# A change to a kernel

A Trainium2 kernel in raw Bass. Each change is traced through the code before it is run; then its result is given, and at the end why.

## The inputs

From the reference program:

~~~python
D_MODEL = 1024
BATCH = 1
SEQ = 256
DEPTH = 1
SSD_EXPAND = 2
D_INNER = SSD_EXPAND * D_MODEL
SSD_HEAD_DIM = 64
SSD_HEADS = D_INNER // SSD_HEAD_DIM
SSD_GROUPS = 8
SSD_STATE = 128
SSD_CONV = 5
SSD_CHUNK = 128
CONV_DIM = D_INNER + 2 * SSD_GROUPS * SSD_STATE
ATTN_HEAD_DIM = 64
ATTN_Q_HEADS = D_MODEL // ATTN_HEAD_DIM
ATTN_KV_HEADS = 4
ATTN_WIDTH = ATTN_Q_HEADS * ATTN_HEAD_DIM
KV_WIDTH = ATTN_KV_HEADS * ATTN_HEAD_DIM
WINDOW = 128
BLOCK = 128
N_BUCKETS = 32
MAX_DISTANCE = 128
D_FF = 4 * D_MODEL
EPS = 1e-6
IN_SPLITS = (D_INNER, CONV_DIM, 2 * SSD_HEADS, ATTN_WIDTH, KV_WIDTH, KV_WIDTH, 2 * D_MODEL)
N_IN = sum(IN_SPLITS)
GRID_W = 64
N_HEADS = 8
HEAD_DIM = 64
ATTN_WIDTH_2 = N_HEADS * HEAD_DIM
CONV_WIDTH = D_MODEL // 2
CONV_K = 3
WIN_ROWS_MAX = 8
WIN_COLS = 16
Q_COL_BLOCK = 16
KEY_COL_SPAN = 32
D_FF_2 = 4 * D_MODEL
NEG_INF = -1e30
PROJ_SPLITS = [ATTN_WIDTH_2, ATTN_WIDTH_2, ATTN_WIDTH_2, CONV_WIDTH, CONV_WIDTH, CONV_WIDTH, D_MODEL]
def setup_inputs(seed=0):
    out = dict(first_inputs(seed))
    for name, value in second_inputs(seed + 1).items():
        if name != "x":
            out[name + "_2"] = value
    return out
def setup_inputs(seed=0):
    import zlib
    import numpy as np
    out = dict(_drawn_inputs(seed))
    spreads = {}
    factors = {'attn_sink': 8.0,
     'norm1_g_2': 4.884,
     'q_norm_g_2': 64.0,
     'k_norm_g_2': 64.0,
     'norm2_g_2': 35.408,
     'rpb_2': 8.0}
    for name, (base, spread) in spreads.items():
        noise = np.random.default_rng([zlib.crc32(name.encode()), seed]).standard_normal(out[name].shape)
        drawn = base * np.exp(spread * noise) if base else spread * noise
        out[name] = __import__('jax').numpy.asarray(drawn.astype(out[name].dtype))
    for name, factor in factors.items():
        out[name] = (out[name] * factor).astype(out[name].dtype)
    return out
~~~

## The kernel

This version passes the check below. Parts that the changes do not touch are left out, as marked.

~~~python
import math
from contextlib import ExitStack
import concourse.bass as bass
from concourse import mybir
F32 = mybir.dt.float32
F32R = mybir.dt.float32r
I32 = mybir.dt.int32
ALU = mybir.AluOpType
ACT = mybir.ActivationFunctionType
AX_X = mybir.AxisListType.X
P = 128
TOK = 256
# ... lines 13 to 34 left out
GRID_W = 64
XROW2 = TOK + 2
RAW_RING = 3
SPLIT_RING = 3
# ... lines 39 to 44 left out
KV_COLS = 512 + 64
KV_TILES = 3
# ... lines 47 to 74 left out
PARAM_AT = {}
# ... lines 76 to 82 left out
TAPS_AT = {9: 0, 13: 1, 15: 2, 17: 3, 19: 4, 21: 5, 23: 6, 25: 7}
# ... lines 84 to 98 left out
    for name, first, form, count in STRETCHES:
        assert first == len(table)
        before = sum(row[0] == name for row in table)
# ... lines 102 to 110 left out
def build(nc, w_stream, w_kv, x_in, params_in, table_in, onehot_in, gate_bias_in, post_in, rpb_in,
# ... lines 112 to 114 left out
    with ctx:
# ... lines 116 to 126 left out
        def param(name):
            first, width = PARAM_AT[name]
# ... lines 129 to 155 left out
        row_scale = scratch("row_scale", [P, 3, 2])
# ... lines 157 to 238 left out
        ps = ctx.enter_context(nc.psum_tensor("ps", [P, 8, 512], F32))
        def sem(name):
            return ctx.enter_context(nc.semaphore(name))
        landed = [sem(f"piece_landed{i}") for i in range(RAW_RING)]
        hi_ready, lo_ready, piece_done = sem("hi_ready"), sem("lo_ready"), sem("piece_done")
        half_landed, half_lo = sem("half_landed"), sem("half_lo")
        quarter_hi = [sem(f"quarter_hi{i}") for i in range(2)]
        warm_ready = sem("warm_ready")
        filled = [sem(f"bank_filled{b}") for b in range(8)]
        drained = [sem(f"bank_drained{b}") for b in range(8)]
        act_chain, dve_chain = sem("act_chain"), sem("dve_chain")
        x_landed = [sem(f"x_landed{r}") for r in range(RT)]
        first_params_landed, params_landed, rel_landed = (
            sem("first_params_landed"), sem("params_landed"), sem("rel_landed"))
        row_one, rel_saved, bias1_landed = sem("row_one"), sem("rel_saved"), sem("bias1_landed")
        pads_zero, a_ready = sem("pads_zero"), sem("a_ready")
        ssq_ready, meansq_ready, root_ready = sem("ssq_ready"), sem("meansq_ready"), sem("root_ready")
        hn_ready, turned_hi, x_ready = sem("hn_ready"), sem("turned_hi"), sem("x_ready")
        dt_neg, dt_exp, adt_ready, state_scaled = sem("dt_neg"), sem("dt_exp"), sem("adt_ready"), sem("state_scaled")
        negmax_ready, exp_ready, prob_ready, ot_hi_ready = (
            sem("negmax_ready"), sem("exp_ready"), sem("prob_ready"), sem("ot_hi_ready"))
# ... lines 260 to 265 stand in the diff
        ndt_ready = sem("ndt_ready")
        decay_scaled, own_ready, x_state_ready = sem("decay_scaled"), sem("own_ready"), sem("x_state_ready")
        pool_chain = sem("pool_chain")
        adt_wide_ready, cum_hi_ready, tables_ready, cum_s_ready = (
            sem("adt_wide_ready"), sem("cum_hi_ready"), sem("tables_ready"), sem("cum_s_ready"))
        gated, gsq_ready, gmean_ready, groot_ready, y_normed = (
            sem("gated"), sem("gsq_ready"), sem("gmean_ready"), sem("groot_ready"), sem("y_normed"))
        gate_bias_landed, gate_bias_second, gate_bias_rest, gate_ready = (
            sem("gate_bias_landed"), sem("gate_bias_second"), sem("gate_bias_rest"), sem("gate_ready"))
        mixed_ready, post_landed = sem("mixed_ready"), sem("post_landed")
        lows_out, square_ready, ff_hi_ready, ff_ready = (
            sem("lows_out"), sem("square_ready"), sem("ff_hi_ready"), sem("ff_ready"))
        bias2_landed, bias2_masked = sem("bias2_landed"), sem("bias2_masked")
        hsum_ready, hmean_ready, hroot_ready, qk_normed = (
            sem("hsum_ready"), sem("hmean_ready"), sem("hroot_ready"), sem("qk_normed"))
        tap2_ready, conv2_ready, co_hi_ready, co_ready = (
            sem("tap2_ready"), sem("conv2_ready"), sem("co_hi_ready"), sem("co_ready"))
        scale_ready, wide_ready = sem("scale_ready"), sem("wide_ready")
        out_saved = sem("out_saved")
        uses, fills, where = [0] * 8, [0] * 8, {}
        def ready(eng, key):
            eng.wait_ge(*where[key][2])
        def emptied(eng, key):
            eng.wait_ge(drained[where[key][0]], where[key][1] + 1)
        def drain_of(key):
            return drained[where[key][0]], 1
# ... lines 292 to 295 left out
        def _(pe):
# ... lines 297 to 306 left out
            def three(o, act_hi, act_lo, hi, lo, weights_still, first, last):
                pairs = ([(hi, act_hi), (hi, act_lo), (lo, act_hi)] if weights_still
                         else [(act_hi, hi), (act_hi, lo), (act_lo, hi)])
                for n, (still, moving) in enumerate(pairs):
                    ins = pe.matmul(o, still, moving, start=first and n == 0, stop=last and n == 2,
                                    skip_group_check=True)
                return ins
# ... lines 314 to 321 left out
            def stream_hi_first(s):
                name, form, chunk, part, opens, closes = slots[s]
                hi, lo = w_hi[s % SPLIT_RING], w_lo[s % SPLIT_RING]
# ... lines 325 to 357 left out
                if form == "tok":
                    regions = [(h, True, ps[:, bank0 + h, :], slice(h * P, h * P + P), slice(0, 512))
                               for h in range(2)]
                else:
                    regions = [(h, i == 0, ps[:, bank0 + h, i * TOK:i * TOK + TOK], slice(0, TOK),
                                slice((2 * h + i) * P, (2 * h + i) * P + P)) for h in range(2) for i in range(2)]
                def product(o, act, w, kt, tokens, cols, first, last):
                    k, c = 4 * part + kt, slice(kt * 512 + cols.start, kt * 512 + cols.stop)
                    a, b = act[:, k, tokens], w[:, c]
                    return pe.matmul(o, a if form == "tok" else b, b if form == "tok" else a, start=first, stop=last,
                                     skip_group_check=True)
                for kt in range(4):
                    if kt % 2 == 0:
                        pe.wait_ge(turned_hi, turned_first + 2 * part + kt // 2 + 1)
                    for h, lead, o, tokens, cols in regions:
                        product(o, ht_hi, hi, kt, tokens, cols, opens and lead and kt == 0, False)
                        product(o, ht_hi, lo, kt, tokens, cols, False, False)
                emptied(pe, (key, 2 * part)), emptied(pe, (key, 2 * part + 1))
                for h, lead, o, tokens, cols in regions:
                    for kt in range(4):
                        ins = product(o, ht_lo, hi, kt, tokens, cols, False, closes and kt == 3)
# ... lines 379 to 384 left out
            def stream_crossed(s, between=None):
                name, part = slots[s][0], slots[s][3]
                a_hi, a_lo = gathered[name]
                pe.wait_ge(lo_ready, s + 2)
                for r in range(RT):
                    for n in range(2):
                        b = 2 * n + r
                        for t in range(2):
# ... lines 393 to 404 stand in the diff
                            ins.then_inc(*fill_of((name, n, r)))
                where[(name, 1, 1)][2] = (piece_done, s + 2)
            def stream_rows(s, bank0, norm, first_turned):
                name = slots[s][0]
                for r in range(RT):
                    claim((name, 0, r), bank0 + r)
                    tokens = slice(r * P, r * P + P)
                    for part in range(2):
                        pe.wait_ge(lo_ready, s + part + 1)
                        hi, lo = split_home(s + part)
                        pe.wait_ge(turned_hi, first_turned + 2 * r + part + 1)
                        for kt in range(4):
                            for m, w in enumerate((hi, lo)):
# ... lines 418 to 423 left out
                        for kt in range(4):
                            ins = pe.matmul(ps[:, bank0 + r, :], ht_lo[:, 4 * part + kt, tokens],
                                            hi[:, kt * 512:kt * 512 + 512], start=False, stop=part == 1 and kt == 3,
# ... lines 427 to 432 left out
            def stream_first(s):
                hi, lo = w_hi[s], w_lo[s]
# ... lines 435 to 471 left out
            def stream_wide(s, bank_of, together, between=None):
                name, form, chunk, part, opens, closes = slots[s]
                hi, lo = w_hi[s % SPLIT_RING], w_lo[s % SPLIT_RING]
                def cols(kt, i):
# ... lines 476 to 502 left out
            def stream_kv(s):
                part, opens, closes = slots[s][3:]
                hi, lo = w_hi[s % SPLIT_RING], w_lo[s % SPLIT_RING]
                tiles = tiles_of(part)
# ... lines 507 to 530 left out
            def stream(s, between=None, later=None):
                name, form, chunk, part, opens, closes = slots[s]
                hi, lo = w_hi[s % SPLIT_RING], w_lo[s % SPLIT_RING]
# ... lines 534 to 546 left out
                if form == "acc":
                    a_hi, a_lo = gathered[name]
                    tiles = [(n, r) for r in range(RT) for n in range(2)] if closes else \
                        [(n, r) for n in range(2) for r in range(RT)]
                    if name in hi_first and part == 0:
# ... lines 552 to 555 left out
                        for n, r in tiles:
                            for kt in range(2):
                                cols = slice(kt * 1024 + n * 512, kt * 1024 + n * 512 + 512)
# ... lines 559 to 562 left out
                        for n, r in tiles:
                            for kt in range(2):
                                cols = slice(kt * 1024 + n * 512, kt * 1024 + n * 512 + 512)
# ... lines 566 to 569 left out
                    for n, r in tiles:
# ... lines 571 to 573 left out
                        for kt in range(2):
                            k = 2 * part + kt
                            cols = slice(kt * 1024 + n * 512, kt * 1024 + n * 512 + 512)
# ... lines 577 to 733 left out
            def ssd_diagonal(g):
                claim(("y_turned", g), 4)
                pe.wait_ge(decay_scaled, 2 * (g + 1))
                for c in range(RT):
                    for pair_of in range(2):
                        for e in range(2):
                            h = 2 * pair_of + e
                            o = (2 * c + pair_of) * P
                            ins = pe.matmul(ps[e * HD:e * HD + HD, 4, o:o + P], xtok(c, g * GW + h * HD, HD),
                                            decay[g % 2][c][:, h, :], start=True, stop=True)
                ins.then_inc(*fill_of(("y_turned", g)))
# ... lines 745 to 785 left out
            def slot_middle(s):
# ... lines 787 to 804 left out
                        emptied(pe, ("v2", 0, 0)), emptied(pe, ("v2", 0, 1))
                    scores("a2", a, lambda h: qk2_t[:, 2 * (a % 2) + h, :],
                           lambda h: qk2_t[:, 4 + 2 * (a % 2) + h, :])
                if s in TURN_AT:
                    conv_turn(TURN_AT[s])
                if 0 <= s - 28 < GROUPS:
# ... lines 811 to 819 stand in the diff
            pe.wait_ge(warm_ready, 1)
            for _ in range(WARM):
                pe.matmul(ps[:, 3, :], warm[:, 0:P], warm[:, :], start=True, stop=True)
            pe.wait_ge(first_params_landed, 16)
            norm_turn(0, both_rows)
            for s in range(SLOTS):
# ... lines 826 to 834 left out
                if name in ("mo", "mo2"):
                    if name == "mo" and part < 2:
                        emptied(pe, ("ff0", 0)), emptied(pe, ("ff0", 1))
                    else:
                        pe.wait_ge(ff_ready, part - 1 + (part == 14) + (16 if name == "mo2" else 0))
# ... lines 840 to 908 left out
        def _(sp):
            for r in range(RT):
                sp.dma_start(x_first[:, r, :], x_in[r * P:r * P + P, :]).then_inc(x_landed[r], 16)
            sp.dma_start(params[:, 0:FIRST_PARAMS], params_in[:, 0:FIRST_PARAMS]).then_inc(first_params_landed, 16)
            for s in range(SLOTS):
                if s >= RAW_RING:
                    sp.wait_ge(lo_ready, s - RAW_RING + 1)
                if slots[s][0] == "kv":
                    first = KV_TILES * KV_COLS * slots[s][3]
                    sp.dma_start(raw[s % RAW_RING][:, 0:width(s)], w_kv[:, first:first + width(s)]
                                 ).then_inc(landed[s % RAW_RING], 16)
                elif s == 0:
                    for half, done in enumerate((half_landed, landed[0])):
                        sp.dma_start(raw[0][:, half * 1024:half * 1024 + 1024],
                                     bass.AP(tensor=w_stream.tensor, offset=half * P * 1024, ap=[[1024, P], [1, 1024]])
                                     ).then_inc(done, 16)
                else:
                    sp.dma_start(raw[s % RAW_RING][:, :], w_stream[piece_of[s]]).then_inc(
                        landed[s % RAW_RING], 16)
                if s == 1:
# ... lines 929 to 938 stand in the diff
            def link(ins):
                chain[0] += 1
                ins.then_inc(act_chain, 1)
                act.wait_ge(act_chain, chain[0])
            def split_hi(s):
                act.wait_ge(landed[s % RAW_RING], 16 * (s // RAW_RING + 1))
# ... lines 945 to 961 left out
            def take_root(count, rows=slice(0, RT)):
# ... lines 963 to 978 left out
            def post_squares(name, r, squared, count, between=None):
# ... lines 980 to 1013 left out
            def exps(a, logit, first, sink):
                act.wait_ge(negmax_ready, first + a + 1)
# ... lines 1016 to 1022 left out
            def decay_exps(g, c):
# ... lines 1024 to 1027 left out
                act.activation(decay[g % 2][c][:, :, :], ps[:, 5, :].rearrange("p (h l) -> p h l", h=PER_GROUP),
                               ACT.Exp).then_inc(*drain_of(key))
# ... lines 1030 to 1041 left out
            def prob_out(name, a, half, prob_t):
                key = (name + "p", a, half)
                ready(act, key)
                act.activation(prob_t[a % 2][:, :, 2 * half:2 * half + 2, :],
                               ps[:, 6 + half, :].rearrange("p (j h i) -> p j h i", j=2, h=2),
                               ACT.Copy).then_inc(*drain_of(key))
            def feed_forward(name, c):
                first = 8 * (name == "mi2") + c
                for half in range(2):
                    b = 4 * (c % 2) + 2 * half
                    ready(act, (name, c, 2 * half)), ready(act, (name, c, 2 * half + 1))
                    if c > 1 or name == "mi2":
                        act.wait_ge(ff_ready, 2 * first - 3 + half)
                    act.activation(ff_sum[half][:, :, :], ps[:, b:b + 2, TOK:2 * TOK],
                                   ACT.Copy).then_inc(lows_out, 1)
                for half in range(2):
                    act.wait_ge(square_ready, 2 * first + half - 1)
# ... lines 1059 to 1080 left out
            for s in range(SLOTS):
                if 0 <= s - 28 < GROUPS:
# ... lines 1083 to 1087 left out
                    act.activation(cb[:, :, :], ps[:, 7, 0:2 * P].rearrange("p (c l) -> p c l", c=2),
                                   ACT.Copy).then_inc(*drain_of(key))
# ... lines 1090 to 1104 left out
                if s == 0:
                    ready(act, "rel")
                    act.activation(rel_row[:, :], ps[0:Q_HEADS, 4, :], ACT.Copy).then_inc(*drain_of("rel"))
# ... lines 1108 to 1116 left out
                elif name == "q" and closes:
                    for half in range(2):
                        ready(act, ("q", chunk, half))
                        f = 4 * chunk + 2 * half
                        act.activation(q_t[:, f:f + 2, ::-1],
                                       ps[:, bank(("q", chunk, half)), :].rearrange("p (a b) -> p a b", a=2),
                                       ACT.Copy, scale=HD ** -0.5).then_inc(*drain_of(("q", chunk, half)))
                if name == "kv" and closes:
                    ready(act, ("kv", 0, 0))
                    act.activation(k_t[:, :, :], ps[:, bank(("kv", 0, 0)), :].rearrange("p (a b) -> p a b", a=2),
                                   ACT.Copy).then_inc(*drain_of(("kv", 0, 0)))
                if s == S_KV + 3:
                    act.wait_ge(dt_neg, 1)
                    act.activation(dtw[:, 2], dtw[:, 1], ACT.Exp).then_inc(dt_exp, 1)
                    for r in range(RT):
                        act.activation(v_tok[:, r, :], ps[:, 6 + r, 0:256], ACT.Copy).then_inc(*drain_of(("kv", 0, 1 + r)))
                if 0 <= s - 10 < 8:
                    values_hi(s - 10)
                if s in TURN_AT:
# ... lines 1136 to 1138 left out
                    for r in range(RT):
# ... lines 1140 to 1142 left out
                        act.activation(dest, ps[:, bank(("turn", c, r)), :],
                                       ACT.Copy).then_inc(*drain_of(("turn", c, r)))
                for c in SILU_AT.get(s, ()):
                    conv_active(c)
                if s == 9:
                    ready(act, "sums")
                    act.activation(sums[:, :, :], ps[:, 7, 0:4 * HEADS].rearrange("p (a b) -> p a b", a=4),
                                   ACT.Exp).then_inc(*drain_of("sums"))
                if 0 <= s - 8 < 8:
                    exps(s - 8, logit1, 0, True)
                if name == "xbc" and closes:
# ... lines 1154 to 1161 left out
                    for half in range(2):
                        key = ("xbc", c, half)
                        ready(act, key)
                        act.activation(conv_in[k][:, 2 * half:2 * half + 2, PAD:PAD + TOK],
                                       ps[:, bank(key), :].rearrange("p (a b) -> p a b", a=2),
                                       ACT.Copy).then_inc(*drain_of(key))
# ... lines 1168 to 1272 left out
                if name in ("q2", "k2") and closes:
# ... lines 1274 to 1276 left out
                    for r in range(RT):
# ... lines 1278 to 1284 left out
                        act.activation(ff_tmp[0][:, :], ps[:, bank(key), :],
                                       ACT.Square, scale=scale).then_inc(*drain_of(key))
# ... lines 1287 to 1289 left out
                if name == "v2" and closes:
                    for r in range(RT):
                        ready(act, ("v2", 0, r))
                        act.activation(v2[:, r, :], ps[:, bank(("v2", 0, r)), :],
                                       ACT.Copy, scale=row_scale[:, 0, r:r + 1]).then_inc(*drain_of(("v2", 0, r)))
                if s == 93:
                    for j in range(4):
                        key = ("qk", j)
                        ready(act, key)
                        act.activation(qk2_t[:, 2 * j:2 * j + 2, ::-1 if j < 2 else 1],
                                       ps[:, bank(key), :].rearrange("p (a b) -> p a b", a=2),
                                       ACT.Copy, scale=qk_gain[:, j // 2:j // 2 + 1]).then_inc(*drain_of(key))
# ... lines 1302 to 1310 left out
                if name in ("cb2", "cc2", "ch2") and closes:
                    dest = {"cb2": cb2, "cc2": cc2, "ch2": ch2}[name]
                    for i in range(4):
                        ready(act, (name, 0, i))
                        act.activation(dest[:, i, :, :], ps[:, i, :].rearrange("p (h t) -> p h t", h=2),
                                       ACT.Copy).then_inc(*drain_of((name, 0, i)))
# ... lines 1317 to 1327 left out
                if name == "g2" and closes:
                    for r in range(RT):
# ... lines 1330 to 1334 left out
                        act.activation(gates2[:, r, chunk * 512:chunk * 512 + 512], ps[:, bank(key), :],
                                       ACT.Sigmoid, scale=row_scale[:, 0, r:r + 1]).then_inc(*drain_of(key))
# ... lines 1337 to 1347 left out
        def _(dve):
# ... lines 1349 to 1353 left out
            def split_lo(s):
                dve.wait_ge(hi_ready, s + 1)
                hi, lo = split_home(s)
# ... lines 1357 to 1390 left out
            def turned_lo_gain(name, j, hi, lo, column):
# ... lines 1392 to 1398 left out
                ins.then_inc(*drain_of((name, j)))
            def mix_lo(j):
                for q in range(4):
# ... lines 1402 to 1404 left out
                    dve.tensor_tensor(ht_lo[:, 2 * q:2 * q + 2, :],
                                      ps[:, bank(key), :].rearrange("p (a b) -> p a b", a=2),
                                      ht_hi[:, 2 * q:2 * q + 2, :].bitcast(F32),
                                      ALU.subtract).then_inc(*drain_of(key))
            def post_norm(name, which, r, between=None):
                row = slice(r, r + 1)
                half_first = name == "wo" and r == 1
                def scaled_by_gain(n):
                    cols = slice(n * 512, n * 512 + 512)
                    dve.tensor_tensor(hn[:, r, cols], ps[:, 2 * n + r, :], g_post[:, which, cols],
                                      ALU.mult).then_inc(*drain_of((name, n, r)))
# ... lines 1416 to 1431 left out
                if name == "mo":
                    link(dve.tensor_tensor(rstd[:, row], rstd[:, row], row_scale[:, 1, row], ALU.mult))
                for n in range(2):
# ... lines 1435 to 1437 left out
                    for at0 in (n * 512, n * 512 + 256):
                        cols = slice(at0, at0 + 256)
                        dve.scalar_tensor_tensor(x[:, r, cols], hn[:, r, cols], rstd[:, row],
                                                 x[:, r, cols], ALU.mult, ALU.add).then_inc(x_ready, 1)
            def norm_rows_lo(j, r):
                for k in range(2):
# ... lines 1444 to 1452 left out
                    ins.then_inc(*drain_of(key))
            def first_squares():
                for r in range(RT):
                    dve.wait_ge(lows_out, r + 1)
                    dve.scalar_tensor_tensor(ff_tmp[r][:, :], ff_tmp[r][:, :], 0.0, ps[:, r, :], ALU.max,
                                             ALU.mult).then_inc(*drain_of(("mi", 0, r)))
            def first_lo():
                for r in range(RT):
                    dve.wait_ge(ff_hi_ready, r + 1)
                    dve.tensor_tensor(ff_lo[:, 0:4, r * P:r * P + P], ps[:, 2 + r, :].rearrange("p (f t) -> p f t", f=4),
                                      ff_hi[:, 0:4, r * P:r * P + P].bitcast(F32),
                                      ALU.subtract).then_inc(*drain_of(("ff0", r)))
            def add_residual(name):
# ... lines 1466 to 1471 stand in the diff
                                                           row_scale[:, 1, r:r + 1], x[:, r, cols],
                                                           ALU.mult, ALU.add)
                        else:
                            ins = dve.tensor_tensor(x[:, r, cols], ps[:, 2 * n + r, :], x[:, r, cols], ALU.add)
                        ins.then_inc(*drain_of((name, n, r)))
            def softmax_sink(a):
# ... lines 1478 to 1483 left out
                for e in range(2):
                    key = ("a1s", a, e)
                    ready(dve, key)
                    for h in range(2):
                        i, head = 2 * e + h, 8 * (u // 2) + 2 * (u % 2) + 4 * e + h
                        ins = dve.tensor_tensor_reduce(logit1[k][:, i, :], ps[:, 4 + e, h * TOK:h * TOK + TOK],
                                                       bias1[:, head, at0:at0 + TOK], 1.0,
                                                       sink[:, 4 * u + i:4 * u + i + 1], ALU.add, ALU.max,
                                                       soft[:, k, 0, i:i + 1])
                    ins.then_inc(*drain_of(key))
                emptied(dve, ("a1s", a, 0)), emptied(dve, ("a1s", a, 1))
                link(dve.tensor_scalar(soft[:, k, 1, :], soft[:, k, 0, :], -1.0, None, ALU.mult))
                dve.tensor_tensor(soft[:, k, 2, :], soft[:, k, 1, :], sink[:, 4 * u:4 * u + 4],
                                  ALU.add).then_inc(negmax_ready, 1)
            def softmax_max(name, a, logit, bias):
# ... lines 1499 to 1501 left out
                for half in range(2):
                    key = (name + "s", a, half)
                    ready(dve, key)
                    dve.scalar_tensor_tensor(logit[k][:, 2 * half:2 * half + 2, :],
                                             ps[:, 4 + half, :].rearrange("p (h j) -> p h j", h=2),
                                             HD ** -0.5, bias(half), ALU.mult,
                                             ALU.add).then_inc(*drain_of(key))
# ... lines 1509 to 1511 left out
            def values_lo(a):
                r, tiles = a // 4, slice(2 * (a % 4), 2 * (a % 4) + 2)
                dve.wait_ge(ot_hi_ready, a + 1)
                dve.tensor_tensor(ot_lo[:, tiles, r * P:r * P + P],
                                  ps[:, 7, 0:2 * P].rearrange("p (h i) -> p h i", h=2),
                                  ot_hi[:, tiles, r * P:r * P + P].bitcast(F32),
                                  ALU.subtract).then_inc(*drain_of(("a1o", a)))
            def softmax_divide(a, logit, first, sink):
                k = a % 2
                dve.wait_ge(exp_ready, first + a + 1)
# ... lines 1522 to 1528 left out
            def softplus():
                dve.wait_ge(dt_exp, 1)
                t, e, z, w, p = dtw[:, 0], dtw[:, 2], dtw[:, 3], dtw[:, 4], dtw[:, 5]
                link(dve.tensor_scalar(w, e, 2.0, None, ALU.add))
# ... lines 1533 to 1536 left out
                for k in range(LOG1P_TERMS - 1, 0, -1):
                    link(dve.scalar_tensor_tensor(p, p, 1.0 / (2 * k + 1), w, ALU.add, ALU.mult))
                link(dve.scalar_tensor_tensor(p, p, 1.0, z, ALU.add, ALU.mult))
                link(dve.tensor_scalar(t, t, 0.0, None, ALU.max))
                link(dve.scalar_tensor_tensor(dt[:, :, :], p, 2.0, t, ALU.mult, ALU.add))
# ... lines 1542 to 1554 left out
            def log_ratio():
                m, z, w = dtw[:, 2], dtw[:, 3], dtw[:, 4]
                link(dve.tensor_scalar(w, m, 1.0, None, ALU.add))
# ... lines 1558 to 1560 left out
            def log_series(terms):
                w, p = dtw[:, 4], dtw[:, 5]
                for k in terms:
                    if k == LOG1P_TERMS:
                        link(dve.tensor_scalar(p, w, 1.0 / (2 * k + 1), None, ALU.mult))
                    else:
                        link(dve.scalar_tensor_tensor(p, p, 1.0 / (2 * k + 1), w, ALU.add, ALU.mult))
            def minus_log():
# ... lines 1569 to 1578 stand in the diff
                            dve.wait_ge(conv_tap0, 4 * c + i + 1)
                        else:
                            dve.wait_ge(dve_chain, done[i])
                        ins = dve.scalar_tensor_tensor(acc_of(c)[:, i, :], conv_in[k][:, i, tap:tap + TOK],
                                                       conv_w[:, tap, f:f + 1], acc_of(c)[:, i, :],
                                                       ALU.mult, ALU.add)
                        if n < 3:
                            chain[0] += 1
                            done[i] = chain[0]
                            ins.then_inc(dve_chain, 1)
                        else:
                            ins.then_inc(conv_tapped, 1)
            def per_head(values, count):
                return values.unsqueeze(2).to_broadcast([P, count, HD])
            def ssd_choose(g, c):
                ready(dve, ("decay", g, c, 0)), ready(dve, ("decay", g, c, 1))
                both = [ps[:, 5 + d, :].rearrange("p (h l) -> p h l", h=PER_GROUP) for d in range(2)]
                dve.copy_predicated(both[0], tri[:, 2].bitcast(I32).unsqueeze(1).to_broadcast([P, PER_GROUP, P]),
                                    both[1]).then_inc(*drain_of(("decay", g, c, 1)))
# ... lines 1598 to 1635 left out
            def ssd_gate(g):
# ... lines 1637 to 1643 left out
                ins.then_inc(*drain_of(("off", g)))
                dve.wait_ge(x_state_ready, 2 * (g + 1))
                dve.wait_ge(skip_ready, g + 1)
                dve.tensor_tensor(own, ps[:, 4, :].rearrange("p (c f) -> p c f", c=2), skipped[g % 2][:, :, :], ALU.add).then_inc(*drain_of(("y", g)))
# ... lines 1648 to 1657 left out
            def gate_bias(chunk):
                for r in range(RT):
# ... lines 1660 to 1662 left out
                    dve.tensor_tensor(v, ps[:, bank(key), :], v, ALU.add).then_inc(*drain_of(key))
            def decay_tables():
                dve.wait_ge(cum_hi_ready, 1)
                dve.tensor_tensor(cum_lo[:, :, :], ps[:, 6, :].rearrange("p (u l) -> p u l", u=4),
                                  cum_hi[:, :, :].bitcast(F32), ALU.subtract).then_inc(*drain_of("cum"))
                link(dve.tensor_scalar(cum_sign[:, :, :], cum_hi[:, :, :].bitcast(F32), quad[:, 0:1], None, ALU.mult))
                emptied(dve, "cum")
                dve.scalar_tensor_tensor(cum[:, :, :], cum_lo[:, :, :], quad[:, 1:2], cum_sign[:, :, :],
                                         ALU.mult, ALU.add).then_inc(cum_ready, 1)
            def feed_forward(name, c):
                first = 8 * (name == "mi2") + c
                for half in range(2):
                    v = ff_sum[half]
                    dve.wait_ge(lows_out, 2 * first + half + 1)
                    for i in range(2):
                        key = (name, c, 2 * half + i)
                        dve.tensor_tensor(v[:, i, :], ps[:, bank(key), 0:TOK], v[:, i, :],
                                          ALU.add).then_inc(*drain_of(key))
# ... lines 1681 to 1683 left out
                for half in range(2):
                    dve.wait_ge(ff_hi_ready, 2 * first + half + 1)
# ... lines 1686 to 1688 left out
            def mix(j, dest, first, second):
                for r in range(RT):
                    for n in range(2):
# ... lines 1692 to 1696 left out
                        dve.tensor_tensor(own, ps[:, 2 * n + r, :], own, ALU.mult).then_inc(*drain_of(key))
                        emptied(dve, key)
                        emptied(dve, (first, n, r))
                        dve.tensor_tensor(a, a, b, ALU.add).then_inc(mixed_ready, 1)
            def gate_first(name, dest, half):
                for r in range(RT):
                    for n in range(2):
                        ready(dve, (name, n, r))
                        v = dest[:, r, half * D + n * 512:half * D + n * 512 + 512]
                        dve.tensor_tensor(v, ps[:, 2 * n + r, :], v, ALU.mult).then_inc(*drain_of((name, n, r)))
# ... lines 1707 to 1709 left out
            for kt in range(2):
                cols = slice(512 * kt, 512 * kt + 512)
                dve.wait_ge(quarter_hi[kt], 1)
                dve.tensor_tensor(w_lo[0][:, cols], raw[0][:, cols], w_hi[0][:, cols].bitcast(F32),
# ... lines 1714 to 1716 left out
                turned_lo_gain("norm0", j, ht_hi, ht_lo, lambda f: gain[:, 0, f:f + 1])
                if j == 0:
                    dve.wait_ge(hi_ready, 1)
                    dve.tensor_tensor(w_lo[0][:, 1024:], raw[0][:, 1024:], w_hi[0][:, 1024:].bitcast(F32),
                                      ALU.subtract).then_inc(lo_ready, 1)
            split_lo(1)
# ... lines 1723 to 1729 stand in the diff
                    dve.wait_ge(gate_ready, 1)
                    gate_first("ao", gates, 1)
                if s == LAST_TAPS:
                    conv_taps(7, (2, 3))
                if s + AHEAD < SLOTS and s != S_Q2 - 1 and not late and not 28 <= s < 37:
                    split_lo(s + AHEAD)
# ... lines 1736 to 1740 left out
                if name == "kv" and closes:
                    for r in range(RT):
                        ready(dve, ("kv", 0, 1 + r))
                    link(dve.tensor_tensor(dtw[:, 0], ps[:, 6:8, 256:KV_COLS - 256],
                                           param("dt_bias").unsqueeze(1).to_broadcast([P, RT, 2 * HEADS]), ALU.add))
                    dve.scalar_tensor_tensor(dtw[:, 1], dtw[:, 0], -1.0, dtw[:, 0], ALU.mult,
                                             ALU.min).then_inc(dt_neg, 1)
                if name == "q" and closes and chunk:
                    for half in range(2):
                        dve.wait_ge(later_lows, half + 1)
                        for i in range(2 * half, 2 * half + 2):
                            v = q_t[:, 4 + i, ::-1]
                            dve.scalar_tensor_tensor(v, ps[:, WIDE_Q[i], 0:TOK], HD ** -0.5, v, ALU.mult,
                                                     ALU.add).then_inc(*drain_of(("q", 1, i)))
                if s == S_KV + 3:
                    softplus()
                if 0 <= s - 7 < 8:
                    softmax_sink(s - 7)
# ... lines 1759 to 1765 stand in the diff
                    softmax_divide(s - 8, logit1, 0, True)
                if s == 7:
                    log_exponent()
                if s == 8:
                    log_ratio()
                if s == 11:
# ... lines 1772 to 1811 left out
                if s == S_MI - 1:
                    dve.wait_ge(post_landed, 48)
                    post_norm("wo", 0, 0)
                    def between():
                        split_lo(S_MI + 1)
                        norm_rows_lo(1, 0)
# ... lines 1818 to 1837 left out
                if s == S_Q2 + 2:
                    ready(dve, "scale")
                    dve.tensor_copy(scale_row[:, 0, :], ps[:, 4, 0:TOK]).then_inc(*drain_of("scale"))
                    emptied(dve, "scale")
                    link(dve.tensor_tensor(scale_row[:, 1, :], scale_row[:, 0, :], scale_row[:, 0, :], ALU.mult))
                if name in ("q2", "k2") and closes:
                    part_of = 0 if name == "q2" else 1
                    for r in range(RT):
                        emptied(dve, (name, 0, r))
                        o = (2 * part_of + r) * HEADS2
                        dve.tensor_reduce(hstat[:, 0, o:o + HEADS2],
                                          ff_tmp[0][:, :].rearrange("p (h d) -> p h d", h=HEADS2), AX_X,
                                          ALU.add).then_inc(hsum_ready, 1)
# ... lines 1851 to 1861 left out
                if 0 <= s - 97 < 4:
# ... lines 1863 to 1865 left out
                    dve.tensor_tensor(o2_lo[:, 2 * g:2 * g + 2, r * P:r * P + P],
                                      ps[:, 7, 0:2 * P].rearrange("p (h i) -> p h i", h=2),
                                      o2_hi[:, 2 * g:2 * g + 2, r * P:r * P + P].bitcast(F32),
                                      ALU.subtract).then_inc(*drain_of(("a2o", a)))
# ... lines 1870 to 1926 left out
        def _(pool):
# ... lines 1928 to 1957 left out
            pool.tensor_scalar(cum_s[0][:, :, :], cum[:, :, :], quad[:, 10:11], quad[:, 18:19],
                               ALU.mult, ALU.add).then_inc(cum_s_ready, 1)
# ... lines 1960 to 1971 left out
            for cols, done in ((slice(512, 1024), gate_bias_second), (slice(1024, 2 * D), gate_bias_rest)):
                for r in range(RT):
                    pool.dma_start(gates[:, r, cols], gate_bias_in[cols].partition_broadcast(P)).then_inc(done, 16)
# ... lines 1975 to 2000 left out
def packed(inputs):
# ... lines 2002 to 2036 left out
    first = np.clip(col - 8, 0, GRID_W - 16)[:, None]
    cols = np.arange(GRID_W)[None, :]
# ... lines 2039 to 2083 left out
~~~

## The check

Each version is built for the chip and then run in the instruction-level simulator with its race detector on. The run must end, and the outputs must be finite and agree with the reference within bounds. A version can fail by a data race, a semaphore race, a deadlock, NaN or inf, wrong values, a read of memory that it has not written, or a refusal by the build. The simulator fills memory that was never written with NaN and refuses most reads of bytes that still belong to an earlier tile. The race detector takes semaphore waits and drains, with what follows from them, as order. Queue order serves between TensorE's matmuls and transposes, except in the row-tile case below; on another engine it does not order a compute instruction's write after an earlier compute instruction's read, whatever the distance. It also counts as data races, when nothing orders them, two engines on one PSUM bank and 32-partition quadrant, reads included; two matmuls from different row tiles of one tiling mode into one bank and quadrant; and two Pool instructions in which different Q7 cores both read or both write the same 16 partitions, the cores being counted from each operand's start partition. A wait on an engine's compute instruction covers its earlier compute instructions. Most reads of SBUF or PSUM bytes last written under another tensor's name are refused, padding included.

## Change 1, to the kernel above

~~~diff
--- before.py
+++ after.py
@@ -260,6 +260,7 @@
         conv_tap0, conv_tapped, conv_silu, z_first_silu = (
             sem("conv_tap0"), sem("conv_tapped"), sem("conv_silu"), sem("z_first_silu"))
         z_last_silu, skip_ready = sem("z_last_silu"), sem("skip_ready")
+        first_columns, first_updated = sem("first_columns"), sem("first_updated")
         conv_scaled, gated2 = sem("conv_scaled"), sem("gated2")
         later_lows = sem("later_lows")
         cum_ready = sem("cum_ready")
@@ -393,12 +394,18 @@
                             hi, lo = split_home(s + t)
                             if between and (r, n, t) == (1, 1, 1):
                                 between()
-                            for kt in range(2):
-                                k = 2 * (part + t) + kt
-                                cols = slice(kt * 1024 + n * 512, kt * 1024 + n * 512 + 512)
-                                ins = three(ps[:, b, :], a_hi[:, k, r * P:r * P + P],
-                                            a_lo[:, k, r * P:r * P + P], hi[:, cols], lo[:, cols],
-                                            False, False, t == 1 and kt == 1)
+                            halves = 2 if name == "mo2" and b == 3 and t == 1 else 1
+                            width_of = 512 // halves
+                            for q in range(halves):
+                                for kt in range(2):
+                                    k = 2 * (part + t) + kt
+                                    first = kt * 1024 + n * 512 + q * width_of
+                                    cols = slice(first, first + width_of)
+                                    ins = three(ps[:, b, q * width_of:q * width_of + width_of],
+                                                a_hi[:, k, r * P:r * P + P], a_lo[:, k, r * P:r * P + P],
+                                                hi[:, cols], lo[:, cols], False, False, t == 1 and kt == 1)
+                                if q < halves - 1:
+                                    ins.then_inc(first_columns, 1)
                             if b == 3:
                                 ins.then_inc(piece_done, 1)
                         if b < 3:
@@ -811,9 +818,9 @@
                     ssd_decay(s - 28, 1)
                 if 0 <= s - 29 < GROUPS:
                     ssd_states(s - 29)
-                    ssd_diagonal(s - 29)
             def slot_later(s):
                 if 0 <= s - 29 < GROUPS:
+                    ssd_diagonal(s - 29)
                     ssd_across(s - 29)
                     ssd_turn_back(s - 29)
             turn_between = {"wo": lambda: norm_rows_turn(1, 0), "mo": lambda: norm_rows_turn(2, 0), "wo2": lambda: norm_turn(3, row_and_half)}
@@ -929,10 +936,16 @@
                     sp.dma_start(params[:, FIRST_PARAMS:], params_in[:, FIRST_PARAMS:]).then_inc(params_landed, 16)
             for r in range(RT):
                 for n in range(2):
+                    if n and r:
+                        sp.wait_ge(first_updated, 1)
+                        sp.dma_start(out[P:2 * P, 512:768], x[:, 1, 512:768]).then_inc(out_saved, 16)
+                        emptied(sp, ("mo2", 1, 1))
+                        sp.dma_start(out[P:2 * P, 768:1024], x[:, 1, 768:1024]).then_inc(out_saved, 16)
+                        continue
                     emptied(sp, ("mo2", n, r))
                     sp.dma_start(out[r * P:r * P + P, n * 512:n * 512 + 512],
                                  x[:, r, n * 512:n * 512 + 512]).then_inc(out_saved, 16)
-            sp.wait_ge(out_saved, 64)
+            sp.wait_ge(out_saved, 80)
         @block.scalar
         def _(act):
             chain = [0]
@@ -1466,6 +1479,15 @@
                 for r in range(RT):
                     for n in range(2):
                         cols = slice(n * 512, n * 512 + 512)
+                        if name == "mo2" and n and r:
+                            dve.wait_ge(first_columns, 1)
+                            dve.scalar_tensor_tensor(x[:, 1, 512:768], ps[:, 3, 0:256], row_scale[:, 1, 1:2],
+                                                     x[:, 1, 512:768], ALU.mult, ALU.add).then_inc(first_updated, 1)
+                            ready(dve, (name, 1, 1))
+                            ins = dve.scalar_tensor_tensor(x[:, 1, 768:1024], ps[:, 3, 256:512], row_scale[:, 1, 1:2],
+                                                           x[:, 1, 768:1024], ALU.mult, ALU.add)
+                            ins.then_inc(*drain_of((name, 1, 1)))
+                            continue
                         ready(dve, (name, n, r))
                         if name == "mo2":
                             ins = dve.scalar_tensor_tensor(x[:, r, cols], ps[:, 2 * n + r, :],
@@ -1569,10 +1591,12 @@
                 f, z, p = dtw[:, 1], dtw[:, 3], dtw[:, 5]
                 link(dve.scalar_tensor_tensor(p, p, 1.0, z, ALU.add, ALU.mult))
                 dve.scalar_tensor_tensor(ndt[:, :, :], p, -2.0, f, ALU.mult, ALU.add).then_inc(ndt_ready, 1)
-            def conv_taps(c, tiles):
+            def conv_taps(c, tiles, between=None):
                 k = c % 2
                 done = {}
                 for n, tap in enumerate((0, 1, 3, 4)):
+                    if n == 2 and between:
+                        between()
                     for i in tiles:
                         f = 4 * c + i
                         if n == 0:
@@ -1723,7 +1747,7 @@
             for s in range(SLOTS):
                 if 28 <= s <= 36:
                     scan_slot(s)
-                if 0 <= s - 10 < 8:
+                if 0 <= s - 10 < 8 and s != 14:
                     values_lo(s - 10)
                 late = s in (S_WO - 1, S_MI - 1, S_WO2 - 1, S_MI2 - 1)
                 if s == S_SO - 1:
@@ -1759,7 +1783,7 @@
                 if 0 <= s - 8 < 8 and s not in SILU_AT:
                     softmax_divide(s - 8, logit1, 0, True)
                 if s in TAPS_AT:
-                    conv_taps(TAPS_AT[s], (0, 1))
+                    conv_taps(TAPS_AT[s], (0, 1), (lambda: values_lo(4)) if s == 13 else None)
                 if s - 1 in TAPS_AT and s != LAST_TAPS:
                     conv_taps(TAPS_AT[s - 1], (2, 3))
                 if 0 <= s - 8 < 8 and s in SILU_AT:
~~~

### Trace

1. The diff, hunk by hunk.
- a. Two new semaphores, `first_columns` and `first_updated`.
- b. `stream_crossed`: for `name == "mo2"`, `b == 3`, `t == 1`, the matmuls are split into two column halves of PSUM bank 3, and `first_columns` is incremented after the first half.
- c. `ssd_diagonal(s - 29)` moves from `slot_middle` to the head of `slot_later` (bank 4, `decay_scaled`).
- d. SP: the store of `out[128:256, 512:1024]` becomes two DMAs, behind `first_updated` and `emptied(sp, ("mo2", 1, 1))`; the final wait goes from 64 to 80.
- e. DVE `add_residual`: for `mo2`, `n = r = 1`, two `scalar_tensor_tensor` reads of bank 3, columns 0:256 and 256:512.
- f. `conv_taps` gains a `between` hook, called at `n == 2`.
- g. `values_lo(4)` is skipped at `s == 14`.
- h. `values_lo(4)` is called inside `conv_taps` at `s == 13` (bank 7, `ot_hi_ready`).

2. Hunk b, run by hand. The loop order is r, n, t, and `b = 2 * n + r` gives banks 0, 2, 1, 3. Only `(r, n, t) = (1, 1, 1)` has `halves = 2`, `width_of = 256`.
- q = 0: kt = 0 gives `first = 512`, columns 512:768; kt = 1 gives 1536:1792. The output is `ps[:, 3, 0:256]`. Six matmuls; the last carries `then_inc(first_columns, 1)`.
- q = 1: columns 768:1024 and 1792:2048, output `ps[:, 3, 256:512]`. Six matmuls; the last carries `piece_done`.
Together the halves cover the old ranges 512:1024 and 1536:2048. Does the split disturb the accumulation? `three` is called with `first` False, so no matmul has `start=True` and no written-bits are cleared; earlier pieces wrote all 512 columns, so both halves add. With `halves = 1`, `first = kt * 1024 + n * 512` and the width is 512, which reproduces the removed lines for every other trip. The arithmetic is unchanged.

3. Does `mo2` pass through `stream_crossed`? The call site is left out. If it did not, `first_columns` would never be incremented and `dve.wait_ge(first_columns, 1)` would never be met. The printed function tests `name == "mo2"`, and the trace goes on with that path taken once, so `first_columns` reaches exactly 1.

4. Hunk e against hunk b. The DVE lines are `dve.wait_ge(first_columns, 1)` and then a read of `ps[:, 3, 0:256]` on all 128 partitions. That wait covers the q = 0 matmuls and the TensorE work before them. The q = 1 matmuls write `ps[:, 3, 256:512]`, the same bank, all four quadrants. Is anything placed between these two accesses?
- On TensorE: after `ins.then_inc(first_columns, 1)` the loop goes straight to q = 1. `three` holds only `pe.matmul`, and there is no wait on `first_updated` or `drained[3]`. The hook `between()` is called before the q loop, so it cannot sit between the halves.
- On DVE: the waits ahead of the first read are `ready(dve, ("mo2", 0, 0))`, `("mo2", 1, 0)` and `("mo2", 0, 1)`. These are the fills of banks 0, 2 and 1, attached under `if b < 3` to matmuls that come before any bank 3 work of this call. None of them is later than q = 0.
- `ready(dve, (name, 1, 1))` waits on `(piece_done, s + 2)`, set by the last line of `stream_crossed` and reached at the end of q = 1. It stands after the first read, and so guards only the second.
The first read and the six q = 1 writes are therefore unordered. The Trainium skill, page "PSUM — Partial Sum Buffer", states that two engines on one bank and quadrant collide even at disjoint columns, and that guarding must go by bank and quadrant rather than by address. The check counts two engines on one bank and quadrant as a data race. The missing order is in the code, not in the timing, so it holds on every schedule.

5. The rest of hunk e. Each instruction has one PSUM input; the same page allows VectorE one tensor input from PSUM. The SBUF input `x` and the pointer scalar `row_scale[:, 1, 1:2]` start at partition 0, and the scalar equals the old `r:r + 1` at r = 1. The two instructions touch `x[:, 1, 512:768]` and `x[:, 1, 768:1024]`, which are disjoint from each other and from the three earlier tiles, so there is no same-engine hazard. `drain_of((name, 1, 1))` is still incremented once, on the second instruction.

6. Hunk d. The DMAs are (0,0), (0,1), (1,0) and two for (1,1): five times 16 is 80, which matches `sp.wait_ge(out_saved, 80)`, a wait for the full total. The first half store reads `x[:, 1, 512:768]` after `first_updated`, which its writer increments. The second reads 768:1024 after the drain that its writer increments. The destinations are disjoint and cover 512:1024. `first_updated` has one increment and one wait. This hunk closes.

7. Hunk c. `ssd_diagonal(g)` keeps its own `claim(("y_turned", g), 4)` and `pe.wait_ge(decay_scaled, 2 * (g + 1))`, for g = 0 at s = 29 up to g = 7 at s = 36, with waits 2 to 16. It still comes after `ssd_states(g)` and before `ssd_across(g)` and `ssd_turn_back(g)`. It reads `decay[g % 2]` later than before. A later write of that buffer is `decay_exps(g + 2, c)`, which reads bank 5 filled for group g + 2; TensorE issues `ssd_decay(g + 2, 1)` at s = g + 30, a slot after the diagonal at s = g + 29. Where `ssd_decay(g + 2, 0)` is issued, and the waits of `decay_exps`, are left out, so this cannot be settled from the printed lines.

8. Hunks f to h. `TAPS_AT[13] = 1`, so at s = 13 `conv_taps(1, (0, 1), ...)` runs taps 0 and 1, then `values_lo(4)`, then taps 3 and 4. `values_lo` is still called once for each a, in order: 3 at the top of s = 13, 4 within s = 13, 5 at s = 15. It waits `ot_hi_ready >= 5`, which covers its reads of `ot_hi[:, 0:2, 128:256]` (r = 1, tiles 0:2) and follows the ScalarE step `values_hi(4)` at ScalarE's s = 14. Can DVE now block on something that needs its own later work? Between the new and the old position lie the last taps of `conv_taps(1, (0, 1))` and, if 13 is in `SILU_AT`, `softmax_divide(5)`. `split_lo(15)` or its like, `softmax_sink(6)` and the divide for a = 4 (at s = 12) come earlier. ScalarE at s = 13 runs `exps(5)`, whose `negmax_ready` comes from `softmax_sink(5)` at s = 12. `SILU_AT`, `conv_active` and `values_hi` are left out, so a cycle through `conv_tapped` is neither shown nor excluded. Inside `conv_taps`, `values_lo` does not touch `chain`, so the `done[i]` values stay right.

9. Weighing. Steps 2, 5 and 6 close. Steps 3, 7 and 8 rest partly on lines that are left out and show no fault in the printed lines; a deadlock at slot 13 would be met earlier but is only possible. Step 4 shows a certain fault: the DVE read of `ps[:, 3, 0:256]` behind `first_columns` alone is unordered against the TensorE writes to `ps[:, 3, 256:512]` in the same bank and quadrants. The forecast is a data race, reported as a PSUM bank conflict on bank 3 at the end of the kernel.

Verdict before the run: it fails with a data race (chance of passing: 4 in 100).

### Result

The version failed with a data race.

~~~text
PsumBankConflict: PSUM bank conflict (core 0): DVE READ(ps) and the earlier PE WRITE(ps) both use PSUM bank 3, partitions 0-31, and nothing orders them: the earlier instruction is PE instruction #4937 and engine DVE is only synchronized with PE instructions through #4931.
Prior Instruction I-5951 :  PE Matmult out=[dt.float32@ps_set+1792:[[4096, 128], [1, 256]]] in=[dt.float32r@w_hi2_54_set+1792:[[2048, 128], [1, 256]], dt.float32r@ff_lo_132_set+8064:[[8192, 128], [1, 128]]] start_tensor_calc=False stop_tensor_calc=True tile_size=(128, 128) tile_position=(0, 0)  update:S[piece_done]++1
Current Instruction I-9507 : DVE TensorScalarPtr wait:S[first_columns]>=1 out=[dt.float32@x_77_set+1536:[[2048, 128], [1, 256]]] in=[dt.float32@ps_set+1536:[[4096, 128], [1, 256]], dt.float32@row_scale_68_set+3:[[6, 128], [1, 1]], dt.float32@x_77_set+1536:[[2048, 128], [1, 256]]] op0=AluOpType.mult reverse0=False op1=AluOpType.add reverse1=False apply_transpose=False is_tensor_scalar_addr=False is_scalar_tensor_tensor=True is_tensor_tensor_scan=False negate_second_output=False  update:S[first_updated]++1
~~~

## Trying a fix

Step 4 found it: PE #4937 is the last of six q = 1 matmuls, writing bank 3 from column 256, while the DVE read is ordered only through #4931, the `first_columns` matmul. A repair must order q = 1 after that read; waiting on `first_updated` keeps the early half store.

~~~diff
--- before.py
+++ after.py
@@ -407,4 +407,5 @@
                                 if q < halves - 1:
                                     ins.then_inc(first_columns, 1)
+                                    pe.wait_ge(first_updated, 1)
                             if b == 3:
                                 ins.then_inc(piece_done, 1)
~~~

TensorE now starts q = 1 only after the DVE update has finished reading bank 3, and `piece_done` still guards the second read. The new risk is a deadlock, but the first update needs only q = 0, the earlier fills of banks 0, 2 and 1, and DVE work likely fed by earlier pieces. `first_updated` reaches 1 once and both waits ask for 1. The failed run had reached the final update, which makes a hidden earlier fault unlikely. Chance of passing: 93 in 100.

The patched version passed the check.

The run confirms that the added wait cures the fault in the simulator; the patched version was not run on a chip. It gives up the overlap of the first-half update with the q = 1 matmuls and keeps the early half store. "A repair must order q = 1 after that read" is false: `ready(dve, (name, 1, 1))` before the first read would also serve. The forecast guessed at the left-out DVE work.

## Why change 1 failed

The rule comes from the Trainium skill, page "PSUM — Partial Sum Buffer": guard by bank and 32-partition quadrant, whatever the columns. Before the change, `ready(dve, (name, n, r))` put the one bank 3 read after all its writes. A chip would likely be harmed too (not run): the read is released while six matmuls remain, and that page gives error status 1004 and mostly wrong data for a colliding reader.

The trace in hindsight. Step 4 decided it and holds.

Steps 3, 7 and 8 rested partly on left-out lines. The message settles step 3: the prior matmul is 256 columns wide and updates `piece_done`, so `mo2` takes that path. The patched version keeps the column split, the two stores, the move of `ssd_diagonal` and the earlier `values_lo(4)`. Its pass bears out step 2's accumulation and step 6's count of 80, and closes the doubts of steps 7 and 8, for the simulator and not for the chip. No run tested these hunks one by one. No second fault was named.

To carry over. When a change lets VectorE or ScalarE read part of a matmul result early, check that its read is ordered against each TensorE write to that PSUM bank and quadrant, not just those to the columns read: either the read waits for the last write, or the later writes wait for the read. The same holds for any two engines on one bank and quadrant, reads against reads included.
